# A change to a kernel

A Trainium2 kernel in Tile. Each change is traced through the code before it is run; then its result is given, and at the end why.

## The inputs

From the reference program:

~~~python
D_MODEL = 1024
BATCH = 1
SEQ = 512
DEPTH = 2
GRID_W = 64
CTX_LEN = 256
Q_BLOCK = 128
ROPE_BASE = 10000.0
EPS = 1e-6
A_HEADS = 4
A_HD = 64
A_VD = 2 * A_HD
B_HEADS = 8
B_NOPE = 64
B_ROPE = 32
B_QK = B_NOPE + B_ROPE
B_VD = 64
B_QLORA = 384
B_KVLORA = 256
POOL_WINDOWS = (2, 4, 8, 16)
POOL_GROUP = 128
C_WIDTH = len(POOL_WINDOWS) * POOL_GROUP
D_WIDTH = 512
N_BRANCH = 4
BRANCH_W = 512
D_FF = 4 * D_MODEL
IN_SIZES = (2 * A_HEADS * A_HD, 2 * A_HEADS * A_HD, A_HEADS * A_VD,
            B_QLORA, B_KVLORA, B_ROPE,
            C_WIDTH,
            D_WIDTH, D_WIDTH, D_WIDTH,
            N_BRANCH * D_MODEL)
D_IN = sum(IN_SIZES)
kernel_name = 'hybrid_parallel_gated_diffusion_block'
_drawn_inputs = setup_inputs
def setup_inputs(seed: int = 0) -> dict:
    key = jax.random.key(seed)
    ks = jax.random.split(key, 26)
    f32 = jnp.float32
    def nrm(k, shape, scale):
        return jax.random.normal(k, shape, f32) * scale
    def gain(k, shape, noise=0.05):
        return 1.0 + nrm(k, shape, noise)
    return {
        'x': nrm(ks[0], (BATCH, SEQ, D_MODEL), 1.0),
        'c': nrm(ks[1], (BATCH, D_MODEL), 1.0),
        'ctx': nrm(ks[2], (BATCH, CTX_LEN, D_MODEL), 1.0),
        'c_ctx': nrm(ks[3], (D_MODEL,), 1.0),
        'w_mod': nrm(ks[4], (DEPTH, D_MODEL, 6 * D_MODEL), D_MODEL ** -0.5),
        'b_mod': nrm(ks[5], (DEPTH, 6 * D_MODEL), 0.02),
        'g_norm1': gain(ks[6], (DEPTH, D_MODEL)),
        'g_norm2': gain(ks[7], (DEPTH, D_MODEL)),
        'w_in': nrm(ks[8], (DEPTH, D_MODEL, D_IN), D_MODEL ** -0.5),
        'gq_a': gain(ks[9], (DEPTH, A_HD)),
        'gk_a': gain(ks[10], (DEPTH, A_HD)),
        'lam_a': nrm(ks[11], (DEPTH, 4, A_HD), 0.1),
        'g_sub_a': gain(ks[12], (DEPTH, A_VD)),
        'g_cq': gain(ks[13], (DEPTH, B_QLORA)),
        'w_uq': nrm(ks[14], (DEPTH, B_QLORA, B_HEADS * B_QK), B_QLORA ** -0.5),
        'g_ckv': gain(ks[15], (DEPTH, B_KVLORA)),
        'w_ukv': nrm(ks[16], (DEPTH, B_KVLORA, B_HEADS * (B_NOPE + B_VD)), B_KVLORA ** -0.5),
        'gq_b': gain(ks[17], (DEPTH, B_QK)),
        'gk_b': gain(ks[18], (DEPTH, B_QK)),
        'w_pool': nrm(ks[19], (DEPTH, len(POOL_WINDOWS), POOL_GROUP, POOL_GROUP), POOL_GROUP ** -0.5),
        's_pool': gain(ks[20], (DEPTH, C_WIDTH), 0.1),
        'w_conv': nrm(ks[21], (DEPTH, 3, D_WIDTH), 3 ** -0.5),
        'w_branch': nrm(ks[22], (DEPTH, N_BRANCH, BRANCH_W, D_MODEL), BRANCH_W ** -0.5),
        'w_o': nrm(ks[23], (DEPTH, D_MODEL, D_MODEL), D_MODEL ** -0.5),
        'w_ff1': nrm(ks[24], (DEPTH, D_MODEL, D_FF), D_MODEL ** -0.5),
        'w_ff2': nrm(ks[25], (DEPTH, D_FF, D_MODEL), D_FF ** -0.5),
    }
def setup_inputs(seed=0):
    import zlib
    import numpy as np
    out = dict(_drawn_inputs(seed))
    spreads = {}
    factors = {'gq_a': 8.0,
     'gk_a': 8.0,
     'lam_a': 3.855,
     'g_sub_a': 4.611,
     'g_cq': 8.0,
     'g_ckv': 8.0,
     'gq_b': 8.0,
     'gk_b': 8.0}
    for name, (base, spread) in spreads.items():
        noise = np.random.default_rng([zlib.crc32(name.encode()), seed]).standard_normal(out[name].shape)
        drawn = base * np.exp(spread * noise) if base else spread * noise
        out[name] = jnp.asarray(drawn.astype(out[name].dtype))
    for name, factor in factors.items():
        out[name] = (out[name] * factor).astype(out[name].dtype)
    return out
~~~

## The kernel

This version passes the check below. Parts that the changes do not touch are left out, as marked.

~~~python
import math
from contextlib import ExitStack
import concourse.bass as bass
import concourse.tile as tile
from concourse import mybir
from concourse.masks import make_identity
from concourse._compat import with_exitstack
F32 = mybir.dt.float32
F32R = mybir.dt.float32r
I32 = mybir.dt.int32
AF = mybir.ActivationFunctionType
ALU = mybir.AluOpType
AX = mybir.AxisListType
DEPTH = 2
CT = 256
T = 768
# ... lines 17 to 29 stand in the diff
    hpool = pool("h", 16)
    gpool = pool("g", 24)
    xpool = pool("x", 8)
    wrp = pool("wr", 2)
    wpl = pool("w", 6)
# ... lines 35 to 41 stand in the diff
    psp = pool("psp", 1, space=bass.MemoryType.PSUM)
    ptp = pool("ptp", 2, space=bass.MemoryType.PSUM)
    uid = [0]
    def nm(s):
        uid[0] += 1
        return f"{s}_{uid[0]}"
    def g_tile(shape=(128, T), n="g"):
        return gpool.tile(list(shape), F32R, tag="g", name=nm(n))
    def tmp(shape=(128, 800), n="tmp"):
        return tpool.tile(list(shape), F32, tag="tmp", name=nm(n))
# ... lines 52 to 65 stand in the diff
        else:
            hi = wpl.tile([128, n], F32R, tag="w", name=nm("wh"))
            lo = wpl.tile([128, n], F32R, tag="w", name=nm("wl"))
        S.activation(hi, raw, AF.Copy)
        V.tensor_tensor(out=lo, in0=raw, in1=hi, op=ALU.subtract)
        return hi, lo
    def split_to(hi, lo, src):
# ... lines 73 to 79 stand in the diff
        V.tensor_scalar(y.bitcast(I32), v.bitcast(I32), -0.5, 1597463007.0, op0=ALU.mult, op1=ALU.add)
        for _ in range(3):
            V.tensor_tensor(out=t, in0=y, in1=y, op=ALU.mult)
            V.scalar_tensor_tensor(out=h, in0=t, scalar=-0.5, in1=v, op0=ALU.mult, op1=ALU.mult)
            V.scalar_tensor_tensor(out=y, in0=h, scalar=1.5, in1=y, op0=ALU.add, op1=ALU.mult)
        return y
# ... lines 86 to 107 stand in the diff
        V.tensor_scalar(thv, thv, 0.5, 0.5, op0=ALU.mult, op1=ALU.add)
        V.tensor_tensor(out=silu, in0=silu, in1=thv, op=ALU.mult)
    def mod_bias(l, ch, nv):
        m = mods[l][:, 8 * ch:8 * ch + 8, 0:nv]
        V.tensor_tensor(out=m, in0=m, in1=col(l, C_BM + 8 * ch, 8).unsqueeze(2).to_broadcast([128, 8, nv]), op=ALU.add)
# ... lines 113 to 124 stand in the diff
            PE.transpose(pt[:, 2 * j:2 * j + 2], row[0:2, j * 128:(j + 1) * 128], ident[0:2, 0:2])
        V.tensor_tensor(out=mods[l][:, 8 * ch:8 * ch + 8, :], in0=pt.rearrange("p (a b) -> p a b", b=2),
                        in1=col(l, C_BM + 8 * ch, 8).unsqueeze(2).to_broadcast([128, 8, 2]), op=ALU.add)
    def mod_chunk(l, ch):
        nv = 2 if l < DEPTH - 1 or ch < 2 else 1
# ... lines 130 to 142 stand in the diff
                for j in range(4):
                    PE.transpose(pt[:, j * 128:(j + 1) * 128], acc[v][:, (4 * h + j) * 128:(4 * h + j + 1) * 128], ident)
# ... lines 145 to 153 stand in the diff
            for i, (w, a) in enumerate(((wh, ah), (wh, al), (wl, ah))):
                for c0, c1, _ in segs(full):
                    PE.matmul(ps[:, CT + c0:CT + c1], lhsT=w[:, kt, col0:col0 + 128], rhs=a[:, c0:c1],
                              start=(kt == 0 and i == 0), stop=(kt == n - 1 and i == 2))
    def acc_square(x_t, ss, first, full):
        c0 = 0 if full else CT
# ... lines 160 to 165 left out
    def modnorm(l, x_t, ss, c_g, m0, full):
        t0 = 0 if full else 2
# ... lines 168 to 181 left out
        V.tensor_tensor(out=dg[:, t0:6, :], in0=ident.unsqueeze(1).to_broadcast([128, n, 128]),
                        in1=r.unsqueeze(2).to_broadcast([128, n, 128]), op=ALU.mult)
        R = mm()
        for c0, c1, _ in segs(full):
            PE.matmul(R[:, CT + c0:CT + c1], lhsT=ones, rhs=dg[:, c0 // 128:c1 // 128, :].rearrange("p a b -> p (a b)"),
                      start=True, stop=True)
        res = []
        for d in range(8):
# ... lines 190 to 195 left out
            for c0, c1, v in segs(full):
                sh = mods[l][:, 8 * m0 + d, v:v + 1]
                S.activation(hi[:, c0:c1], t[:, c0:c1], AF.Identity, bias=sh)
                V.scalar_tensor_tensor(out=lo[:, c0:c1], in0=t[:, c0:c1], scalar=sh, in1=hi[:, c0:c1].bitcast(F32),
                                       op0=ALU.add, op1=ALU.subtract)
            res.append((hi, lo))
# ... lines 202 to 212 stand in the diff
            def bc(o, n):
                return rw[:, r0 + o:r0 + o + n].unsqueeze(1).to_broadcast([128, 6, n])
            V.tensor_tensor(out=TA[:, 2 * i], in0=ra[:, 0], in1=bc(0, 64), op=ALU.mult)
            V.tensor_tensor(out=TA[:, 2 * i + 1, :, 0:32], in0=ra[:, 1, :, 0:32], in1=bc(32, 32), op=ALU.mult)
            V.tensor_tensor(out=TA[:, 2 * i + 1, :, 32:64], in0=ra[:, 1, :, 32:64], in1=bc(0, 32), op=ALU.mult)
        for i, r0 in enumerate((R_GQB + 64, R_GKB + 64)):
            def bc(o, n):
                return rw[:, r0 + o:r0 + o + n].unsqueeze(1).to_broadcast([128, 6, n])
            V.tensor_tensor(out=TB[:, 2 * i], in0=rb[:, 0], in1=bc(0, 32), op=ALU.mult)
            V.tensor_tensor(out=TB[:, 2 * i + 1, :, 0:16], in0=rb[:, 1, :, 0:16], in1=bc(16, 16), op=ALU.mult)
            V.tensor_tensor(out=TB[:, 2 * i + 1, :, 16:32], in0=rb[:, 1, :, 16:32], in1=bc(0, 16), op=ALU.mult)
        V.tensor_tensor(out=gno, in0=rw[:, R_GQB:R_GQB + 64], in1=rw[:, R_GKB:R_GKB + 64], op=ALU.mult)
        sm = st()
        for i in range(2):
            a = R_LAM + 128 * i
            V.tensor_tensor(out=rw[:, a:a + 64], in0=rw[:, a:a + 64], in1=rw[:, a + 64:a + 128], op=ALU.mult)
            V.tensor_reduce(sm[:, i:i + 1], rw[:, a:a + 64], axis=AX.X, op=ALU.add)
        S.activation(sm[:, 2:4], sm[:, 0:2], AF.Exp)
        li = 0.8 - 0.6 * math.exp(-0.3 * l)
        V.tensor_scalar(neglam, sm[:, 3:4], sm[:, 2:3], -li, op0=ALU.subtract, op1=ALU.add)
    def tokmm(ps, off, n, h, w, tt, passes_w):
        nk = len(h)
        sl = slice(tt * 128, tt * 128 + 128)
        for kt in range(nk):
# ... lines 237 to 251 left out
        res = [(g_tile(n="qkh"), g_tile(n="qkl")) for _ in range(2)]
# ... lines 253 to 285 left out
    def a_v(l, h1, hp):
        w = chunk_w(l, 4 + hp)
        res = [[None, None], [None, None]]
        for hf, tl in enumerate(halves(False)):
# ... lines 290 to 292 left out
            for hd in range(2):
                v = g_tile((128, 3, 2, 128), "va")
                src = ps[:, :768].rearrange("p (n c) -> p n c", c=256)[:, :, hd * 128:(hd + 1) * 128]
# ... lines 296 to 298 left out
    def scores(qh, ql, kh, kl, pr, t, nk):
        ps = psp.tile([128, 1024], F32, tag="s", name=nm("sc"))
# ... lines 301 to 309 stand in the diff
        S.activation(e[:, :nk], ps[:, :nk], AF.Exp, bias=s_[:, i:i + 1], accum_out=s_[:, i + 2:i + 3])
        return e
    def a_attn(l, q, k, v, head, ydr):
        t0 = 2 if l == DEPTH - 1 else 0
        ob = xt_tile(F32, (128, 6, 128), "ob")
        ms = st(16)
        r1 = st(16)
        for t in range(t0, 6):
            nk = CT if t < 2 else T
# ... lines 319 to 325 stand in the diff
            V.tensor_scalar(s_[:, 5:6], s_[:, 2:3], s_[:, 4:5], neglam, op0=ALU.mult, op1=ALU.mult)
            V.scalar_tensor_tensor(out=es[0][:, :nk], in0=es[1][:, :nk], scalar=s_[:, 5:6], in1=es[0][:, :nk],
# ... lines 328 to 331 left out
            for b0 in range(0, nt, 3):
                bn = min(3, nt - b0)
                pt = pst(bn * 128)
# ... lines 335 to 338 left out
            po = pst(256)
            for kt in range(nt):
                rhs = v[kt // 3][:, kt % 3].rearrange("p a b -> p (a b)")
                PE.matmul(po, lhsT=ph[:, kt, :], rhs=rhs, start=(kt == 0), stop=False)
# ... lines 343 to 350 stand in the diff
        r = rsqrt(ms[:, t0:6], n, 1.0 / 128)
# ... lines 352 to 365 stand in the diff
            return x[:, t0:t0 + n, a:b].unsqueeze(2).to_broadcast([128, n, g, b - a])
        V.tensor_tensor(out=rbuf[:, :, :, 0:16], in0=u[:, :, :, 16:32], in1=tb(GS, 0, 16), op=ALU.mult)
        V.tensor_tensor(out=rbuf[:, :, :, 16:32], in0=u[:, :, :, 0:16], in1=tb(GS, 16, 32), op=ALU.mult)
        V.tensor_tensor(out=u, in0=u, in1=tb(GC, 0, 32), op=ALU.mult)
        V.tensor_tensor(out=dst, in0=u, in1=rbuf, op=ALU.add)
# ... lines 371 to 377 left out
        cq = [(g_tile(n="cqh"), g_tile(n="cql")) for _ in range(3)]
# ... lines 379 to 403 left out
        ckv = [(g_tile(n="ckvh"), g_tile(n="ckvl")) for _ in range(2)]
# ... lines 405 to 429 left out
    def b_q(l, cq, g):
# ... lines 431 to 436 left out
        res = [(g_tile(n="bqh"), g_tile(n="bql")) for _ in range(4)]
        for p in range(1 if last else 0, 3):
# ... lines 439 to 451 left out
            def rb(a, n):
# ... lines 453 to 456 left out
            rope_b_apply(qn[:, :, :, 64:96], rr[:, 0], 2, 4, 0, 2 * p, rr[:, 1])
            for h2 in range(2):
# ... lines 459 to 470 stand in the diff
            return hi[:, kt * 256:(kt + 1) * 256], lo[:, kt * 256:(kt + 1) * 256]
        res = [(g_tile(n="bkh"), g_tile(n="bkl")) for _ in range(2)]
        vt = [g_tile((128, 6, 2, 64), "bv") for _ in range(2)]
        for hf, tl in enumerate(halves(False)):
            ps = mm()
            for j, tt in enumerate(tl):
                tokmm(ps, j * 256, 256, ckv, w, tt, None)
            p3 = ps[:, :768].rearrange("p (a f) -> p a f", f=128)
            sq = tmp((128, 6, 64))
            S.activation(sq, p3[:, :, 0:64], AF.Square)
            ss = st(16)
            V.tensor_reduce(ss[:, 0:6], sq, axis=AX.X, op=ALU.add)
            r = rsqrt(ss, 6, 1.0 / 64)
            kn = tmp((128, 6, 96))
            V.tensor_tensor(out=kn[:, :, 0:64], in0=p3[:, :, 0:64], in1=r.unsqueeze(2).to_broadcast([128, 6, 64]), op=ALU.mult)
            V.tensor_tensor(out=kn[:, :, 0:64], in0=kn[:, :, 0:64], in1=gno.unsqueeze(1).to_broadcast([128, 6, 64]), op=ALU.mult)
            S.activation(kn[:, :, 64:96].rearrange("p (n h) f -> p n h f", h=2),
                         krope[:, 3 * hf:3 * hf + 3, :].unsqueeze(2).to_broadcast([128, 3, 2, 32]), AF.Copy)
            for hd in range(2):
                v4 = p3.rearrange("p (n h) f -> p n h f", h=2)[:, :, hd, 64:128]
                vv = vt[hd][:, 3 * hf:3 * hf + 3]
                split_to(vv[:, :, 0, :], vv[:, :, 1, :], v4)
            for hd in range(2):
                pt = pst(384)
                for j in range(3):
                    PE.transpose(pt[:96, j * 128:(j + 1) * 128], kn[:, 2 * j + hd, :], ident)
                split_to(res[hd][0][:96, hf * 384:(hf + 1) * 384], res[hd][1][:96, hf * 384:(hf + 1) * 384], pt[:96, :])
# ... lines 498 to 504 stand in the diff
            nt = nk // 128
            nb = (nt + 2) // 3
            ph = [xt_tile(F32R, (128, 3, 256), "ph") for _ in range(nb)]
# ... lines 508 to 514 stand in the diff
                for b in range(nb):
                    bn = min(3, nt - 3 * b)
                    pt = pst(bn * 128)
# ... lines 518 to 521 left out
            po = pst(256)
            for kt in range(nt):
                for i, b in enumerate((ph, pl)):
                    PE.matmul(po, lhsT=v[:, kt].rearrange("p a b -> p (a b)"), rhs=b[kt // 3][:, kt % 3, :],
# ... lines 526 to 533 stand in the diff
    def pad_segs(full, a, b):
        return ([(0, CT, a)] if full else []) + [(CT, T, b)]
    def pool_branch(l, h1, g, ydr):
        full = l < DEPTH - 1
        wh, wl = dunit(l, g)
        ps = mm()
        dense(ps, wh, wl, 0, h1, full)
# ... lines 541 to 551 stand in the diff
        while w < 2 ** (g + 1):
# ... lines 553 to 564 left out
            ers = (784 - sh,)
# ... lines 566 to 573 stand in the diff
            split_to(dh[:, c0:c1], dl[:, c0:c1], sv)
        ps2 = mm()
        hi, lo = wload(wpool[l, :, g * 128:(g + 1) * 128], 128)
        dense(ps2, hi.unsqueeze(1), lo.unsqueeze(1), 0, [(dh, dl)], full)
# ... lines 578 to 584 stand in the diff
        wh, wl = dunit(l, 12 + i)
        ps = mm()
# ... lines 587 to 589 left out
        wh, wl = dunit(l, 8 + i)
        ps = mm()
# ... lines 592 to 600 stand in the diff
        y = tmp()
# ... lines 602 to 604 left out
        V.scalar_tensor_tensor(out=y[:, lo_:769], in0=u[:, lo_ + 1:770], scalar=wc(1), in1=y[:, lo_:769], op0=ALU.mult, op1=ALU.add)
        V.scalar_tensor_tensor(out=y[:, lo_:769], in0=u[:, lo_ + 2:771], scalar=wc(2), in1=y[:, lo_:769], op0=ALU.mult, op1=ALU.add)
        wh, wl = dunit(l, 4 + i)
        ps = mm()
# ... lines 609 to 615 stand in the diff
        wh, wl = dunit(l, 16 + 8 * n + d)
        ps = mm()
        dense(ps, wh, wl, 0, h1, full)
        gt = pdp.tile([128, T], F32, tag="pd", name=nm("gt"))
# ... lines 620 to 638 stand in the diff
        c0 = 0 if full else CT
# ... lines 640 to 652 stand in the diff
        early = [(n, d) for n in order for d in range(8)][:NG[l]]
        fill = [lambda i=i: conv_branch(l, h1, i, ydr) for i in range(4)]
        fill += [lambda g=g: pool_branch(l, h1, g, ydr) for g in range(4)]
        fill += [lambda n=n, d=d: gate_unit(l, h1, n, d, gdr) for n, d in early]
# ... lines 657 to 666 stand in the diff
            k = a_qk(l, h1, hp, 1)
            v = a_v(l, h1, hp)
# ... lines 669 to 694 stand in the diff
            ys = []
            for k in range(4):
# ... lines 697 to 707 stand in the diff
                ys.append((yh, yl))
            for dp in range(4):
# ... lines 710 to 712 left out
                for dd in range(2):
# ... lines 714 to 720 stand in the diff
                    dense(ps, wbh, wbl, dd * 128, ys, full)
                    if ni == 0:
                        acc[d] = xt_tile(n="acc")
# ... lines 724 to 729 left out
                    if ni == 3:
                        mh = g_tile(n="mh")
# ... lines 732 to 737 stand in the diff
        ss = pdp.tile([128, T], F32, tag="pd", name=nm("ss"))
        for d in range(8):
            hi, lo = wload(wo[l, d], 1024)
# ... lines 741 to 747 stand in the diff
            acc_square(x_t, ss, d == 0, full)
            x_cur.append(x_t)
        h2 = modnorm(l, x_cur, ss, C_G2, 3, full)
        acts = {}
        def ff1(f):
            hi, lo = wload(wff1[l, f], 1024)
# ... lines 754 to 758 left out
            ah = g_tile(n="ah")
# ... lines 760 to 765 stand in the diff
            ps = mm()
            dense(ps, hi.rearrange("p (k c) -> p k c", c=128), lo.rearrange("p (k c) -> p k c", c=128), 0,
                  [acts[8 * c + k] for k in range(8)], full)
# ... lines 769 to 779 stand in the diff
            if c < 3:
                for f in range(2):
# ... lines 782 to 792 stand in the diff
        return np.asarray(i[k], dtype=np.float32)
# ... lines 794 to 820 left out
        row = np.repeat(np.arange(8, dtype=np.float32), 64)
# ... lines 822 to 839 left out
def build(nc, shapes):
# ... lines 841 to 847 stand in the diff
    import concourse.bacc as _bacc
# ... lines 849 to 855 left out
~~~

## The check

Each version is built for the chip and then run in the instruction-level simulator with its race detector on. The run must end, and the outputs must be finite and agree with the reference within bounds. A version can fail by a data race, a semaphore race, a deadlock, NaN or inf, wrong values, a read of memory that it has not written, or a refusal by the build. The simulator fills memory that was never written with NaN and refuses most reads of bytes that still belong to an earlier tile. Tile gives a tile its slot at its first write; tiles of one tag take their slots in the order in which the code first writes them, while other ready work may be reordered; a deadlock over slots is found when the kernel is built.

## Change 1, to the kernel above

~~~diff
--- before.py
+++ after.py
@@ -17,13 +17,259 @@
 EPS = 1e-6
 C_BM, C_G1, C_G2, C_SP, C_WC, C_GCQ, C_GCKV, C_GS, NCOL = 0, 48, 56, 64, 68, 80, 83, 85, 86
 R_GQA, R_GKA, R_GQB, R_GKB, R_LAM, NROW = 0, 64, 128, 224, 320, 576
+LEAD = ({'A': (0.0, 0.95)},) * 2
 NG = (32, 32)
 FS = ((1, 1, 4, 4, 4, 4, 4, 4, 4, 4, 4, 4, 4, 4, 4),) * 2
+class _Rec:
+    def __init__(self, plan, eng, real):
+        self.plan, self.eng, self.real = plan, eng, real
+    def __getattr__(self, meth):
+        def f(*a, **k):
+            self.plan.rec(self.eng, getattr(self.real, meth), meth, a, k)
+        return f
+class Plan:
+    ENG = ('PE', 'ACT', 'DVE', 'POOL', 'SP')
+    def __init__(self):
+        self.ops = []
+        self.keys = []
+        self.phase_ops = {}
+        self.base = 0.0
+        self.stream = 'B'
+    def rec(self, eng, fn, meth, a, k):
+        i = len(self.ops)
+        ap0 = k['out'] if 'out' in k else a[0]
+        outs = [ap0] + ([k['accum_out']] if k.get('accum_out') is not None else [])
+        ins = [x for x in a[(0 if 'out' in k else 1):] if isinstance(x, bass.AP)]
+        ins += [v for n, v in k.items() if n not in ('out', 'accum_out') and isinstance(v, bass.AP)]
+        cost = self.cost(eng, meth, outs[0], ins, k)
+        self.ops.append([eng, fn, a, k, cost, outs, ins])
+        self.keys.append(0.0)
+        self.phase_ops.setdefault(self.stream, []).append(i)
+    def flush(self, span=None, lead=None):
+        tot = {s: sum(self.ops[i][4] for i in o if self.ops[i][0] == 'PE') for s, o in self.phase_ops.items()}
+        all_ = sum(tot.values())
+        for s, o in self.phase_ops.items():
+            t = 0.0
+            f = all_ / max(tot[s], 1.0)
+            off, sc = (lead or {}).get(s, (0.0, 1.0))
+            for i in o:
+                self.keys[i] = self.base + off * all_ + sc * t * f
+                if self.ops[i][0] == 'PE':
+                    t += self.ops[i][4]
+        self.base += all_
+        self.phase_ops = {}
+        self.stream = 'B'
+    @staticmethod
+    def free(ap):
+        n = 1
+        for _, c in ap.ap[1:]:
+            n *= c
+        return n
+    def cost(self, eng, meth, out, ins, k):
+        n = self.free(out)
+        if eng == 'PE':
+            if meth == 'transpose':
+                return 109.0 if n > 64 else 60.0
+            if ins[0].dtype == F32R:
+                return n / 2.4 + 3 if n >= 256 else 4 * n / 2.4
+            return max(853.0, 4 * n / 2.4)
+        if eng == 'ACT':
+            psum = any(x.space == bass.MemoryType.PSUM for x in ins[:1])
+            c = 0.833 * n + (52 if psum else 94)
+            c += 93.0 * (len(ins) - 1) + (93.0 if k.get('accum_out') is not None else 0)
+            return c
+        if eng == 'DVE':
+            psum = any(x.space == bass.MemoryType.PSUM for x in ins) or out.space == bass.MemoryType.PSUM
+            if meth == 'tensor_reduce':
+                return 1.04 * self.free(ins[0]) + 69
+            if meth == 'reciprocal':
+                return 6.4 * n + 69
+            if meth == 'tensor_tensor':
+                return 1.04 * n + 69
+            if meth == 'scalar_tensor_tensor':
+                return 1.04 * n + 69 + 60 * (len(ins) - 2)
+            return (1.04 if psum else 0.52) * n + 69 + 60 * (len(ins) - 1)
+        if eng == 'POOL':
+            return 1.0 * n + 80
+        return 500.0
+    @staticmethod
+    def region(ap):
+        t = ap.tensor
+        dims = list(ap.ap)
+        if ap.space == bass.MemoryType.DRAM:
+            hi = ap.offset + sum((c - 1) * s for s, c in dims) + 1
+            return 0, 1, ap.offset, hi
+        pitch = 1
+        for d in t.shape[1:]:
+            pitch *= d
+        p0, f0 = divmod(ap.offset, pitch)
+        f1 = f0 + sum((c - 1) * s for s, c in dims[1:]) + 1
+        if ap.space == bass.MemoryType.PSUM:
+            f0, f1 = f0 // 512 * 512, (f1 + 511) // 512 * 512
+        return p0, p0 + dims[0][1], f0, f1
+    def order(self):
+        import heapq
+        ops, n = self.ops, len(self.ops)
+        preds = [set() for _ in range(n)]
+        acc = {}
+        tiles = {}
+        for i, (eng, fn, a, k, cost, outs, ins) in enumerate(ops):
+            touched = set()
+            for w, aps in ((0, ins), (1, outs)):
+                for ap in aps:
+                    t = ap.tensor
+                    if not hasattr(t, 'tag'):
+                        continue
+                    nm_ = t.name
+                    r = self.region(ap)
+                    ws, rs = acc.setdefault(nm_, ([], []))
+                    for (q0, q1, g0, g1, j) in ws:
+                        if q0 < r[1] and r[0] < q1 and g0 < r[3] and r[2] < g1 and j != i:
+                            preds[i].add(j)
+                    if w:
+                        for (q0, q1, g0, g1, j) in rs:
+                            if q0 < r[1] and r[0] < q1 and g0 < r[3] and r[2] < g1 and j != i:
+                                preds[i].add(j)
+                    if nm_ not in touched:
+                        touched.add(nm_)
+                        if nm_ not in tiles:
+                            dram = ap.space == bass.MemoryType.DRAM
+                            tiles[nm_] = [None if dram else t.tag, t.tag_meta.bufs if not dram else 0, i, 0]
+                        tiles[nm_][3] += 1
+            for ap in ins:
+                if hasattr(ap.tensor, 'tag'):
+                    acc[ap.tensor.name][1].append((*self.region(ap), i))
+            for ap in outs:
+                if hasattr(ap.tensor, 'tag'):
+                    ws, rs = acc[ap.tensor.name]
+                    r = self.region(ap)
+                    if eng == 'PE':
+                        ws[:] = [x for x in ws if not (x[:4] == r)]
+                    ws.append((*r, i))
+        succ = [[] for _ in range(n)]
+        for i in range(n):
+            for j in preds[i]:
+                succ[j].append(i)
+        npred = [len(p) for p in preds]
+        tagq, tagfree, first = {}, {}, {}
+        optiles = [[] for _ in range(n)]
+        for nm_, (tag, bufs, f, c) in tiles.items():
+            if tag is None:
+                continue
+            if tag not in tagq:
+                tagq[tag] = []
+                tagfree[tag] = [0.0] * bufs
+            tagq[tag].append((f, nm_))
+            first.setdefault(f, []).append(nm_)
+        for tag in tagq:
+            tagq[tag].sort()
+            tagq[tag].reverse()
+        for i, (eng, fn, a, k, cost, outs, ins) in enumerate(ops):
+            s = set(ap.tensor.name for ap in outs + ins if hasattr(ap.tensor, 'tag'))
+            optiles[i] = [x for x in s if tiles[x][0] is not None]
+        left = {nm_: v[3] for nm_, v in tiles.items()}
+        lastuse = {}
+        ready_t = [0.0] * n
+        E = {e: j for j, e in enumerate(self.ENG)}
+        fut = [[] for _ in self.ENG]
+        rdy = [[] for _ in self.ENG]
+        tf = [0.0] * len(self.ENG)
+        dma_free = 0.0
+        res = []
+        def try_slots(i):
+            while first.get(i):
+                nm_ = first[i][-1]
+                tag = tiles[nm_][0]
+                q = tagq[tag]
+                if q[-1][1] != nm_ or not tagfree[tag]:
+                    return False
+                t = heapq.heappop(tagfree[tag])
+                ready_t[i] = max(ready_t[i], t)
+                q.pop()
+                first[i].pop()
+                if q and tagfree[tag]:
+                    wake.append(q[-1][0])
+            return True
+        wake = []
+        depok = [False] * n
+        def enqueue(i):
+            depok[i] = True
+            if try_slots(i):
+                heapq.heappush(fut[E[ops[i][0]]], (ready_t[i], i))
+        def drain():
+            while wake:
+                j = wake.pop()
+                if depok[j] and first.get(j):
+                    if try_slots(j):
+                        heapq.heappush(fut[E[ops[j][0]]], (ready_t[j], j))
+        for i in range(n):
+            if npred[i] == 0:
+                enqueue(i)
+        drain()
+        done = 0
+        while done < n:
+            best, be = None, -1
+            for e in range(len(self.ENG)):
+                if rdy[e]:
+                    c = tf[e]
+                elif fut[e]:
+                    c = max(tf[e], fut[e][0][0])
+                else:
+                    continue
+                if best is None or c < best:
+                    best, be = c, e
+            if be < 0:
+                stuck = [(t, q[-1]) for t, q in tagq.items() if q and not tagfree[t]]
+                raise RuntimeError(f'planner stuck at {done}/{n}: {stuck[:8]}')
+            while fut[be] and fut[be][0][0] <= best:
+                _, i = heapq.heappop(fut[be])
+                heapq.heappush(rdy[be], (self.keys[i], i))
+            _, i = heapq.heappop(rdy[be])
+            eng, cost = ops[i][0], ops[i][4]
+            start = best
+            tf[be] = start + cost
+            fin = start + cost
+            if eng == 'SP':
+                b = 4 * self.free(ops[i][5][0]) * ops[i][5][0].ap[0][1]
+                dma_free = max(dma_free, fin + 650) + b / 360.0
+                fin = dma_free + 900
+            res.append((start, i))
+            done += 1
+            for j in succ[i]:
+                je = ops[j][0]
+                if je == eng:
+                    lat = {'PE': 0.0, 'SP': 0.0}.get(eng, 60.0)
+                else:
+                    lat = 0.0 if eng == 'SP' else (360.0 if je == 'PE' else 180.0)
+                if fin + lat > ready_t[j]:
+                    ready_t[j] = fin + lat
+                npred[j] -= 1
+                if npred[j] == 0:
+                    enqueue(j)
+            for nm_ in optiles[i]:
+                lastuse[nm_] = max(lastuse.get(nm_, 0.0), fin)
+                left[nm_] -= 1
+                if left[nm_] == 0:
+                    tag = tiles[nm_][0]
+                    heapq.heappush(tagfree[tag], lastuse[nm_] + 150.0)
+                    if tagq[tag]:
+                        wake.append(tagq[tag][-1][0])
+            drain()
+        self.model_time = max(tf)
+        return res
+    def replay(self, tc):
+        res = sorted(self.order())
+        with tc.manual_schedule():
+            for _, i in res:
+                eng, fn, a, k = self.ops[i][:4]
+                fn(*a, **k)
 @with_exitstack
 def tile_block(ctx, tc, xT, ccol, wmod, cols, rows, wqkv, wcq, wckv, wuq, wukv, wpool,
                wdense, wbr, wo, wff1, wff2, rope_a, rope_b, edges, out):
     nc = tc.nc
-    V, S, PE = nc.vector, nc.scalar, nc.tensor
+    plan = Plan()
+    V, S, PE = _Rec(plan, 'DVE', nc.vector), _Rec(plan, 'ACT', nc.scalar), _Rec(plan, 'PE', nc.tensor)
+    G, SP = _Rec(plan, 'POOL', nc.gpsimd), _Rec(plan, 'SP', nc.sync)
     def pool(name, bufs=1, **kw):
         return ctx.enter_context(tc.tile_pool(name=name, bufs=bufs, **kw))
     cpool = pool("const")
@@ -35,7 +281,7 @@
     epool = pool("e", 3)
     tpool = pool("tmp", 4)
     pdp = pool("pd", 3)
-    stp = pool("st", 16)
+    stp = pool("st", 12)
     nwp = pool("nw", 2)
     dpool = pool("d", 1, space=bass.MemoryType.DRAM)
     pmm = pool("pmm", 2, space=bass.MemoryType.PSUM)
@@ -52,14 +298,16 @@
     def xt_tile(dt=F32, shape=(128, T), n="xx"):
         return xpool.tile(list(shape), dt, tag="x", name=nm(n))
     def st(n=16):
-        return stp.tile([128, n], F32, tag="st", name=nm("st"))
+        return stp.tile([128, n], F32, tag="st" + plan.stream, name=nm("st"))
     def mm():
         return pmm.tile([128, 1024], F32, tag="mm", name=nm("mm"))
     def pst(cols_):
+        if plan.stream == 'B':
+            return mm()[:, 0:cols_]
         return ptp.tile([128, cols_], F32, tag="pt", name=nm("pst"))
     def wload(src, n, in_g=False):
         raw = wrp.tile([128, n], F32, tag="wr", name=nm("wr"))
-        nc.sync.dma_start(raw, src)
+        SP.dma_start(raw, src)
         if in_g:
             hi = g_tile((128, n), "wgh")
             lo = g_tile((128, n), "wgl")
@@ -73,7 +321,7 @@
         S.activation(hi, src, AF.Copy)
         V.tensor_tensor(out=lo, in0=src, in1=hi, op=ALU.subtract)
     def rsqrt(ss, n, scale):
-        nw = nwp.tile([128, 4, 32], F32, tag="nw", name=nm("nw"))
+        nw = nwp.tile([128, 4, 16], F32, tag="nw" + plan.stream, name=nm("nw"))
         v, y, t, h = (nw[:, i, :n] for i in range(4))
         for a, b, s_ in ([(0, n, scale)] if isinstance(scale, float) else scale):
             V.tensor_scalar(nw[:, 0, a:b], ss[:, a:b], s_, EPS, op0=ALU.mult, op1=ALU.add)
@@ -86,22 +334,22 @@
     ident = cpool.tile([128, 128], F32, name="ident")
     make_identity(nc, ident)
     ones = cpool.tile([128, 128], F32, name="ones")
-    nc.gpsimd.memset(ones, 1.0)
+    G.memset(ones, 1.0)
     ctile = cpool.tile([128, DEPTH, NCOL], F32, name="ctile")
-    nc.sync.dma_start(ctile, cols)
+    SP.dma_start(ctile, cols)
     TA = cpool.tile([128, 4, 6, 64], F32, name="TA")
     TB = cpool.tile([128, 4, 6, 32], F32, name="TB")
     gno = cpool.tile([128, 64], F32, name="gno")
     neglam = cpool.tile([128, 1], F32, name="neglam")
     krope = cpool.tile([128, 6, 32], F32, name="krope")
     edge = cpool.tile([128, 4, 2, 8], F32, name="edge")
-    nc.sync.dma_start(edge, edges)
+    SP.dma_start(edge, edges)
     mods = [cpool.tile([128, 48, 2], F32, name=f"mod{l}") for l in range(DEPTH)]
     def col(l, c, n=1):
         return ctile[:, l, c:c + n]
     silu = cpool.tile([128, 8, 2], F32, name="silu")
     def make_silu():
-        nc.sync.dma_start(silu, ccol)
+        SP.dma_start(silu, ccol)
         th = st(16)
         thv = th.rearrange("p (a b) -> p a b", b=2)
         S.activation(thv, silu, AF.Tanh, scale=0.5)
@@ -113,12 +361,12 @@
     def mod_chunk_pe(l, ch):
         ps = mm()
         for kt in range(8):
-            raw = wrp.tile([128, 1024], F32, tag="wr", name=nm("wm"))
-            nc.sync.dma_start(raw, wmod[l, kt * 128:(kt + 1) * 128, ch * 1024:(ch + 1) * 1024])
+            raw = wpl.tile([128, 1024], F32, tag="w", name=nm("wm"))
+            SP.dma_start(raw, wmod[l, kt * 128:(kt + 1) * 128, ch * 1024:(ch + 1) * 1024])
             for h in range(2):
                 PE.matmul(ps[0:2, h * 512:(h + 1) * 512], lhsT=silu[:, kt, :], rhs=raw[:, h * 512:(h + 1) * 512],
                           start=(kt == 0), stop=(kt == 7))
-        row = wpl.tile([128, 1024], F32, tag="w", name=nm("mrow"))
+        row = wrp.tile([128, 1024], F32, tag="wr", name=nm("mrow"))
         S.activation(row[0:2, :], ps[0:2, :], AF.Copy)
         pt = pst(16)
         for j in range(8):
@@ -130,13 +378,15 @@
         acc = [wpl.tile([128, 1024], F32, tag="w", name=nm("macc")) for _ in range(nv)]
         for kt in range(8):
             raw = wrp.tile([128, 1024], F32, tag="wr", name=nm("wm"))
-            nc.sync.dma_start(raw, wmod[l, kt * 128:(kt + 1) * 128, ch * 1024:(ch + 1) * 1024])
+            SP.dma_start(raw, wmod[l, kt * 128:(kt + 1) * 128, ch * 1024:(ch + 1) * 1024])
             for v in range(nv):
                 if kt == 0:
                     V.tensor_scalar(acc[v], raw, silu[:, kt, v:v + 1], None, op0=ALU.mult)
                 else:
                     V.scalar_tensor_tensor(out=acc[v], in0=raw, scalar=silu[:, kt, v:v + 1], in1=acc[v],
                                            op0=ALU.mult, op1=ALU.add)
+            if kt < 7:
+                yield
         for v in range(nv):
             for h in range(2):
                 pt = pst(512)
@@ -145,9 +395,18 @@
                 V.tensor_reduce(mods[l][:, 8 * ch + 4 * h:8 * ch + 4 * h + 4, v],
                                 pt.rearrange("p (a b) -> p a b", b=128), axis=AX.X, op=ALU.add)
         mod_bias(l, ch, nv)
+        yield
+    modq = []
+    def mod_step(n=1):
+        for _ in range(n):
+            while modq:
+                if next(modq[0], 0) == 0:
+                    modq.pop(0)
+                    continue
+                break
     def segs(full):
         return ([(0, CT, 1)] if full else []) + [(CT, T, 0)]
-    def dense(ps, wh, wl, col0, acts, full, wcols=128):
+    def dense(ps, wh, wl, col0, acts, full):
         n = len(acts)
         for kt in range(n):
             ah, al = acts[kt]
@@ -202,11 +461,11 @@
         return res
     def tables(l):
         rw = tmp((128, NROW), "rw")
-        nc.sync.dma_start(rw, rows[l:l + 1, :].partition_broadcast(128))
+        SP.dma_start(rw, rows[l:l + 1, :].partition_broadcast(128))
         ra = tmp((128, 2, 6, 64), "ra")
-        nc.sync.dma_start(ra, rope_a)
+        SP.dma_start(ra, rope_a)
         rb = tmp((128, 2, 6, 32), "rb")
-        nc.sync.dma_start(rb, rope_b)
+        SP.dma_start(rb, rope_b)
         V.tensor_scalar(rw[:, R_GQA:R_GQA + 64], rw[:, R_GQA:R_GQA + 64], 0.125, None, op0=ALU.mult)
         V.tensor_scalar(rw[:, R_GQB:R_GQB + 96], rw[:, R_GQB:R_GQB + 96], float(96 ** -0.5), None, op0=ALU.mult)
         for i, r0 in enumerate((R_GQA, R_GKA)):
@@ -301,9 +560,9 @@
         for i, (a, b) in enumerate(((qh, kh), (qh, kl), (ql, kh))):
             for c0, c1 in ((0, min(nk, 512)), (512, nk)):
                 if c1 > c0:
-                    ins = PE.matmul(ps[:, c0:c1], lhsT=a[pr, t * 128:t * 128 + 128], rhs=b[pr, c0:c1],
-                                    start=(i == 0), stop=(i == 2))
-        return ps, ins.ins
+                    PE.matmul(ps[:, c0:c1], lhsT=a[pr, t * 128:t * 128 + 128], rhs=b[pr, c0:c1],
+                              start=(i == 0), stop=(i == 2))
+        return ps
     def softmax_exp(ps, nk, s_, i):
         V.tensor_reduce(s_[:, i:i + 1], ps[:, :nk], axis=AX.X, op=ALU.max, negate=True)
         e = epool.tile([128, T], F32, tag="e", name=nm("e"))
@@ -319,7 +578,7 @@
             s_ = st(16)
             es = []
             for j in range(2):
-                ps, _ = scores(q[0], q[1], k[0], k[1], slice(64 * j, 64 * j + 64), t, nk)
+                ps = scores(q[0], q[1], k[0], k[1], slice(64 * j, 64 * j + 64), t, nk)
                 es.append(softmax_exp(ps, nk, s_, j))
             V.reciprocal(s_[:, 4:5], s_[:, 3:4])
             V.reciprocal(r1[:, t:t + 1], s_[:, 2:3])
@@ -343,8 +602,7 @@
                 PE.matmul(po, lhsT=pl[:, kt, :], rhs=rhs, start=False, stop=(kt == nt - 1))
             S.activation(ob[:, t, :], po[:, 128:256], AF.Copy)
             V.tensor_tensor(out=ob[:, t, :], in0=po[:, 0:128], in1=ob[:, t, :], op=ALU.add)
-            jk = tmp((128, 128))
-            S.activation(jk, ob[:, t, :], AF.Square, accum_out=ms[:, t:t + 1])
+            S.activation(po[:, 128:256], ob[:, t, :], AF.Square, accum_out=ms[:, t:t + 1])
         n = 6 - t0
         V.tensor_tensor(out=ms[:, t0:6], in0=ms[:, t0:6], in1=r1[:, t0:6], op=ALU.mult)
         V.tensor_tensor(out=ms[:, t0:6], in0=ms[:, t0:6], in1=r1[:, t0:6], op=ALU.mult)
@@ -352,14 +610,14 @@
         V.tensor_tensor(out=r, in0=r, in1=r1[:, t0:6], op=ALU.mult)
         V.tensor_tensor(out=ob[:, t0:6, :], in0=ob[:, t0:6, :], in1=r.unsqueeze(2).to_broadcast([128, n, 128]), op=ALU.mult)
         li = 0.8 - 0.6 * math.exp(-0.3 * l)
-        yt = tmp()
+        yt = xt_tile(n="yt")
         for b0 in range(t0, 6, 3 if t0 == 0 else 2):
             bn = 3 if t0 == 0 else 2
             pt = pst(bn * 128)
             for b in range(bn):
                 PE.transpose(pt[:, b * 128:(b + 1) * 128], ob[:, b0 + b, :], ident)
             V.tensor_scalar(yt[:, b0 * 128:(b0 + bn) * 128], pt, col(l, C_GS), 1.0 - li, op0=ALU.mult, op1=ALU.mult)
-        nc.scalar.dma_start(ydr[0][head][:, t0 * 128:T], yt[:, t0 * 128:T])
+        SP.dma_start(ydr[0][head][:, t0 * 128:T], yt[:, t0 * 128:T])
     def rope_b_apply(dst, u, n, g, tab, t0, rbuf):
         GC, GS = TB[:, 2 * tab], TB[:, 2 * tab + 1]
         def tb(x, a, b):
@@ -459,12 +717,12 @@
                 pt = pst(512)
                 for hh in range(2):
                     for j in range(2):
-                        ins = PE.transpose(pt[:96, hh * 256 + j * 128:hh * 256 + (j + 1) * 128], qn[:, j, 2 * h2 + hh, :], ident)
+                        PE.transpose(pt[:96, hh * 256 + j * 128:hh * 256 + (j + 1) * 128], qn[:, j, 2 * h2 + hh, :], ident)
                 for hh in range(2):
                     q_ = res[2 * h2 + hh]
                     split_to(q_[0][:96, p * 256:(p + 1) * 256], q_[1][:96, p * 256:(p + 1) * 256],
                              pt[:96, hh * 256:(hh + 1) * 256])
-        return res, ins.ins
+        return res
     def b_kv(l, ckv, hp):
         hi, lo = wload(wukv[l, hp // 2, :, (hp % 2) * 512:(hp % 2 + 1) * 512], 512)
         def w(kt):
@@ -498,7 +756,7 @@
         return res, vt
     def b_attn(l, q, k, v, head, ydr):
         t0 = 1 if l == DEPTH - 1 else 0
-        yt = tmp()
+        yt = xt_tile(n="yt")
         hs = slice((head % 2) * 64, (head % 2) * 64 + 64)
         for pr in range(t0, 3):
             nk = CT if pr == 0 else T
@@ -508,7 +766,7 @@
             pl = [xt_tile(F32R, (128, 3, 256), "pl") for _ in range(nb)]
             for j in range(2):
                 s_ = st(16)
-                ps, gate = scores(q[0], q[1], k[0], k[1], slice(0, 96), 2 * pr + j, nk)
+                ps = scores(q[0], q[1], k[0], k[1], slice(0, 96), 2 * pr + j, nk)
                 e = softmax_exp(ps, nk, s_, 0)
                 V.reciprocal(s_[:, 4:5], s_[:, 2:3])
                 V.tensor_scalar(e[:, :nk], e[:, :nk], s_[:, 4:5], None, op0=ALU.mult)
@@ -526,8 +784,7 @@
                               start=(kt == 0 and i == 0), stop=(kt == nt - 1 and i == 1))
             S.activation(yt[:, pr * 256:(pr + 1) * 256], po, AF.Copy)
         for i in range(2):
-            nc.scalar.dma_start(ydr[1][head // 2][i, hs, t0 * 256:T], yt[64 * i:64 * i + 64, t0 * 256:T])
-        return gate
+            SP.dma_start(ydr[1][head // 2][i, hs, t0 * 256:T], yt[64 * i:64 * i + 64, t0 * 256:T])
     def dunit(l, ct):
         hi, lo = wload(wdense[l, ct], 1024)
         return hi.rearrange("p (k c) -> p k c", c=128), lo.rearrange("p (k c) -> p k c", c=128)
@@ -541,11 +798,11 @@
         s_ = pdp.tile([128, 800], F32, tag="pd", name=nm("pool"))
         lo_ = 0 if full else 272
         if full:
-            nc.gpsimd.memset(s_[:, 0:8], 0.0)
-            nc.gpsimd.memset(s_[:, 264:280], 0.0)
+            G.memset(s_[:, 0:8], 0.0)
+            G.memset(s_[:, 264:280], 0.0)
         else:
-            nc.gpsimd.memset(s_[:, 272:280], 0.0)
-        nc.gpsimd.memset(s_[:, 792:800], 0.0)
+            G.memset(s_[:, 272:280], 0.0)
+        G.memset(s_[:, 792:800], 0.0)
         for c0, c1, o in pad_segs(full, 8, 280):
             S.activation(s_[:, o:o + c1 - c0], ps[:, CT + c0:CT + c1], AF.Copy)
         w, end = 1, 800
@@ -566,8 +823,8 @@
         for e0 in ers:
             eR = s_[:, e0:e0 + 8]
             V.tensor_tensor(out=eR, in0=eR, in1=edge[:, g, 1, :], op=ALU.mult)
-        dh = xt_tile(F32R, n="dh")
-        dl = xt_tile(F32R, n="dl")
+        dh = wpl.tile([128, T], F32R, tag="w", name=nm("dh"))
+        dl = wpl.tile([128, T], F32R, tag="w", name=nm("dl"))
         for c0, c1, o in pad_segs(full, 8 - sh, 280 - sh):
             sv = s_[:, o:o + c1 - c0]
             V.scalar_tensor_tensor(out=sv, in0=sv, scalar=1.0 / w, in1=ps[:, CT + c0:CT + c1], op0=ALU.mult, op1=ALU.subtract)
@@ -578,7 +835,7 @@
         c0 = 0 if full else CT
         y = tmp()
         S.activation(y[:, c0:T], ps2[:, CT + c0:1024], AF.Copy, scale=col(l, C_SP + g))
-        nc.scalar.dma_start(ydr[2][g][:, c0:T], y[:, c0:T])
+        SP.dma_start(ydr[2][g][:, c0:T], y[:, c0:T])
     def conv_branch(l, h1, i, ydr):
         full = l < DEPTH - 1
         c0 = 0 if full else CT
@@ -592,9 +849,9 @@
         dense(ps, wh, wl, 0, h1, full)
         u = pdp.tile([128, 800], F32, tag="pd", name=nm("cu"))
         if full:
-            nc.gpsimd.memset(u[:, 0:1], 0.0)
-        nc.gpsimd.memset(u[:, 257:258], 0.0)
-        nc.gpsimd.memset(u[:, 770:771], 0.0)
+            G.memset(u[:, 0:1], 0.0)
+        G.memset(u[:, 257:258], 0.0)
+        G.memset(u[:, 770:771], 0.0)
         for a, b, o in pad_segs(full, 1, 258):
             V.tensor_tensor(out=u[:, o:o + b - a], in0=ps[:, CT + a:CT + b], in1=px[:, a:b], op=ALU.mult)
         lo_ = 0 if full else 257
@@ -609,7 +866,7 @@
         dense(ps, wh, wl, 0, h1, full)
         for a, b, o in pad_segs(full, 0, 257):
             V.tensor_tensor(out=y[:, o:o + b - a], in0=ps[:, CT + a:CT + b], in1=y[:, o:o + b - a], op=ALU.mult)
-            nc.scalar.dma_start(ydr[3][i][:, a:b], y[:, o:o + b - a])
+            SP.dma_start(ydr[3][i][:, a:b], y[:, o:o + b - a])
     def gate_unit(l, h1, n, d, gdr):
         full = l < DEPTH - 1
         c0 = 0 if full else CT
@@ -620,19 +877,18 @@
         S.activation(gt[:, c0:], ps[:, CT + c0:1024], AF.Tanh, scale=0.5)
         if gdr is None:
             return gt
-        nc.scalar.dma_start(gdr[n][d][:, c0:], gt[:, c0:])
-    E = mybir.EngineType
-    ctx.enter_context(tc.manual_schedule(engines={E.SP}))
+        SP.dma_start(gdr[n][d][:, c0:], gt[:, c0:])
     make_silu()
-    for ch in (1, 0):
-        mod_chunk_pe(0, ch)
+    tables(0)
     x_cur = []
     ss = pdp.tile([128, T], F32, tag="pd", name="ss0")
     for d in range(8):
         x_t = xt_tile()
-        nc.sync.dma_start(x_t, xT[d])
+        SP.dma_start(x_t, xT[d])
         acc_square(x_t, ss, d == 0, True)
         x_cur.append(x_t)
+    for ch in (1, 0):
+        mod_chunk_pe(0, ch)
     x_src = [xT[d] for d in range(8)]
     for l in range(DEPTH):
         full = l < DEPTH - 1
@@ -640,13 +896,12 @@
         ydr = [[dpool.tile([2, 128, T] if n == 1 else [128, T], F32, tag=f"y{l}{n}{k}", name=f"y{l}{n}{k}") for k in range(4)]
                for n in range(4)]
         gdr = [[dpool.tile([128, T], F32, tag=f"g{l}{n}{k}", name=f"g{l}{n}{k}") for k in range(8)] for n in range(4)]
-        tables(l)
         h1 = modnorm(l, x_cur, ss, C_G1, 0, True)
         if l > 0:
             x_src = []
             for d in range(8):
                 dt_ = dpool.tile([128, T], F32, tag=f"xs{l}{d}", name=f"xs{l}{d}")
-                nc.scalar.dma_start(dt_[:, c0:T], x_cur[d][:, c0:T])
+                SP.dma_start(dt_[:, c0:T], x_cur[d][:, c0:T])
                 x_src.append(dt_)
         x_cur = []
         order = (1, 0, 2, 3)
@@ -657,10 +912,12 @@
         nfill = len(fill)
         slots = FS[l]
         def do_fill(i):
-            with tc.high_priority(offset=-20000):
-                while fill and (nfill - len(fill)) < nfill * sum(slots[:i + 1]) / sum(slots):
-                    fill.pop(0)()
-        step = 0
+            while fill and (nfill - len(fill)) < nfill * sum(slots[:i + 1]) / sum(slots):
+                fill.pop(0)()
+                mod_step()
+        if full:
+            modq.extend([mod_chunk(l, ch) for ch in range(2, 6)])
+        plan.flush()
         qkv = []
         for hp in range(2):
             q = a_qk(l, h1, hp, 0)
@@ -669,26 +926,24 @@
             qkv += [(q[0], k[0], v[0]), (q[1], k[1], v[1])]
             do_fill(hp)
         for h in range(4):
+            plan.stream = 'A'
             a_attn(l, *qkv[h], h, ydr)
+            plan.stream = 'B'
             do_fill(2 + h)
-            if l == 0:
-                mod_chunk(0, 2 + h)
         cq, ckv = b_latent(l, h1)
         do_fill(6)
         for g in range(2):
-            if g == 0:
-                q, gate = b_q(l, cq, g)
-            else:
-                with tc.issue_after(gate):
-                    q, gate = b_q(l, cq, g)
+            q = b_q(l, cq, g)
             for i in range(2):
-                with tc.issue_after(gate):
-                    k, v = b_kv(l, ckv, 2 * g + i)
+                k, v = b_kv(l, ckv, 2 * g + i)
                 do_fill(7 + 4 * g + 2 * i)
+                plan.stream = 'A'
                 for hd in range(2):
-                    gate = b_attn(l, q[2 * i + hd], k[hd], v[hd], 4 * g + 2 * i + hd, ydr)
+                    b_attn(l, q[2 * i + hd], k[hd], v[hd], 4 * g + 2 * i + hd, ydr)
+                plan.stream = 'B'
                 do_fill(8 + 4 * g + 2 * i)
         do_fill(99)
+        plan.flush(lead=LEAD[l])
         acc = [None] * 8
         mrg = [None] * 8
         for ni, n in enumerate(order):
@@ -697,11 +952,11 @@
                 yr = tmp()
                 if n == 1:
                     y2 = tmp()
-                    nc.sync.dma_start(yr[:, c0:T], ydr[n][k][0, :, c0:T])
-                    nc.sync.dma_start(y2[:, c0:T], ydr[n][k][1, :, c0:T])
+                    SP.dma_start(yr[:, c0:T], ydr[n][k][0, :, c0:T])
+                    SP.dma_start(y2[:, c0:T], ydr[n][k][1, :, c0:T])
                     V.tensor_tensor(out=yr[:, c0:T], in0=yr[:, c0:T], in1=y2[:, c0:T], op=ALU.add)
                 else:
-                    nc.sync.dma_start(yr[:, c0:T], ydr[n][k][:, c0:T])
+                    SP.dma_start(yr[:, c0:T], ydr[n][k][:, c0:T])
                 yh = g_tile(n="yh")
                 yl = g_tile(n="yl")
                 split_to(yh[:, c0:], yl[:, c0:], yr[:, c0:T])
@@ -714,7 +969,7 @@
                     d = 2 * dp + dd
                     if (n, d) in early:
                         gt = pdp.tile([128, T], F32, tag="pd", name=nm("gt"))
-                        nc.sync.dma_start(gt[:, c0:], gdr[n][d][:, c0:])
+                        SP.dma_start(gt[:, c0:], gdr[n][d][:, c0:])
                     else:
                         gt = gate_unit(l, h1, n, d, None)
                     ps = mm()
@@ -732,6 +987,8 @@
                         ml = g_tile(n="ml")
                         split_to(mh[:, c0:], ml[:, c0:], acc[d][:, c0:])
                         mrg[d] = (mh, ml)
+        mod_step(99)
+        plan.flush()
         m2 = st(16)
         nv = 2 if full else 1
         V.tensor_scalar(m2.rearrange("p (a b) -> p a b", b=2)[:, :, 0:nv], mods[l][:, 16:24, 0:nv], 0.5, None, op0=ALU.mult)
@@ -741,7 +998,7 @@
             ps = mm()
             dense(ps, hi.rearrange("p (k c) -> p k c", c=128), lo.rearrange("p (k c) -> p k c", c=128), 0, mrg, full)
             x_t = xt_tile()
-            nc.sync.dma_start(x_t[:, c0:], x_src[d][:, c0:T])
+            SP.dma_start(x_t[:, c0:], x_src[d][:, c0:T])
             for a, b, v_ in segs(full):
                 V.scalar_tensor_tensor(out=x_t[:, a:b], in0=ps[:, CT + a:CT + b], scalar=m2[:, 2 * d + v_:2 * d + v_ + 1],
                                        in1=x_t[:, a:b], op0=ALU.mult, op1=ALU.add)
@@ -760,6 +1017,7 @@
             al = g_tile(n="al")
             split_to(ah[:, c0:], al[:, c0:], a[:, c0:T])
             acts[f] = (ah, al)
+            mod_step()
         ss = None if not full else pdp.tile([128, T], F32, tag="pd", name=nm("ss"))
         def ff2(c, d):
             hi, lo = wload(wff2[l, c, d], 1024)
@@ -769,11 +1027,15 @@
             for a, b, v_ in segs(full):
                 V.scalar_tensor_tensor(out=x_cur[d][:, a:b], in0=ps[:, CT + a:CT + b], scalar=mods[l][:, 40 + d, v_:v_ + 1],
                                        in1=x_cur[d][:, a:b], op0=ALU.mult, op1=ALU.add)
+            mod_step()
             if c == 3:
                 if full:
                     acc_square(x_cur[d], ss, d == 0, True)
                 else:
-                    nc.scalar.dma_start(out[d], x_cur[d][:, CT:])
+                    SP.dma_start(out[d], x_cur[d][:, CT:])
+        if full:
+            tables(l + 1)
+            modq.extend([mod_chunk(l + 1, ch) for ch in range(6)])
         for f in range(8):
             ff1(f)
         for c in range(4):
@@ -782,11 +1044,11 @@
                     ff1(8 * (c + 1) + f)
             for d in range(8):
                 ff2(c, d)
-                if full and c < 3 and d in (3, 7):
-                    mod_chunk(1, 2 * c + d // 4)
             if c < 3:
                 for f in range(2, 8):
                     ff1(8 * (c + 1) + f)
+        plan.flush()
+    plan.replay(tc)
 def _prep(i):
     import numpy as np
     def A(k):
@@ -841,7 +1103,7 @@
     import concourse.tile as _tile
     args = [nc.dram_tensor(f"in_{k}_dram", list(shapes[k]), F32, kind="ExternalInput").ap() for k in _ORDER]
     o = nc.dram_tensor("out_0_dram", [8, 128, 512], F32, kind="ExternalOutput").ap()
-    with _tile.TileContext(nc) as tc:
+    with _tile.TileContext(nc, schedule_with_timeline_sim=True) as tc:
         tile_block(tc, *args, o)
 def kernel(**inputs):
     import numpy as _np
~~~

### Trace

1. The hunks in order.
   - New `LEAD`, `_Rec`, `Plan`. `V, S, PE, G, SP` become recorders.
   - `stp` 16 -> 12 bufs, with tag `"st"+stream`. `nw` goes from [128,4,32] to [128,4,16], with tag `"nw"+stream`.
   - `pst` in stream B returns a slice of tag `mm`.
   - `wload` and the other printed loads go through `SP`; `memset` goes through `G`.
   - `mod_chunk_pe`: `raw` to tag `w`, `row` to tag `wr`.
   - `mod_chunk` becomes a generator stepped by `mod_step`. `dense` loses an argument.
   - `scores`, `b_q`, `b_attn` no longer return an instruction.
   - `a_attn`: the Square result goes to `po[:,128:256]`. Both `yt` go to tag `x`. `dh`, `dl` go to tag `w`.
   - Printed `nc.scalar` DMAs go to `SP`. `tables` is moved, flushes are added, and `plan.replay(tc)` comes last.
   - `TileContext` gets `schedule_with_timeline_sim=True`.

2. Recorder. `f` stores bound method and arguments and returns None. Does a printed line still use a return value? `ins.ins` is gone from `scores` and `b_q`; `q = b_q(...)` and `ps = scores(...)` match the new returns. `make_identity(nc, ident)` stays direct and is emitted before the replay, so `ident` is written before every transpose. `ones` is first touched by `G.memset`. Omitted lines cannot be checked.

3. Operand capture. `PE.matmul(ps.., lhsT=, rhs=)`: out is `a[0]`, ins come from the keywords. `S.activation(..., bias=, scale=, accum_out=)`: `accum_out` joins outs, AP bias and scale join ins. `V.tensor_scalar(out, in, ap, ...)`: positional APs after the first are ins. `V.scalar_tensor_tensor(out=...)`: all other AP keywords are ins. No access is missed in these forms.

4. Does `order()` keep every dependency? For ins it tests the earlier writers; for outs, writers and readers. PSUM ranges round to 512 words, one bank. A PE write prunes only writers with the identical region, and those are already in `preds[i]`, so the chain is transitive. Readers are never pruned. Example `dense`: kt=0, i=0, then i=1, ... up to kt=7, i=2 on one bank stay in code order, so `start` is first. DRAM tiles `ydr`, `gdr` carry `tag`, so write and reload are ordered by their offset ranges. This closes.

5. Is `sorted(res)` topological? A successor gets `ready_t >= fin + lat`, with fin = start + cost and every cost positive. Its start is therefore strictly later. A new tile's first op waits for `lastuse + 150` of a freed slot, freed only when `left` is 0. The replay thus never first-writes a tile while a needed slot has pending users.

6. Can the planner stick? Tiles of a tag are taken in first-touch code order. The earliest unscheduled op finds its tile at the queue head; it lacks a slot only if more tiles than bufs are live in code order. `try_slots` compares `q[-1][1]` with `first[i][-1]`: an op first-touching two tiles of one tag could mismatch. Printed ops first-write one tile, plus at most an `accum_out` in tag st or a ready tile, so no mismatch. Wakes occur on a freed tag and on each pop that leaves a slot free. What remains is live counts per tag.

7. Tag `mm`, 2 slots of 4 KiB = 4 banks. `psp` has 2 banks, `ptp` 2, total 8, unchanged. `mod_chunk_pe`: `ps` is fully read into `row` before `pst(16)`. `mod_chunk`: `pt` one at a time, called after a fill has returned, with no `mm` live. `b_kv`: `ps` is fully read into `kn` and `vt` before `pst(384)`. `gate_unit` empties its `ps` before the outer `ps = mm()`. These fit. `pst(512)` in `mm` stays in the tile's first bank.

8. Tag `w`, 6 slots, with `acc` now held across yields. Layer 0 fills: 4+4+32 = 40. `slots` sum to 54. `do_fill(0)` does 1 fill and `mod_step` starts chunk 2: two `w` tiles live. A fill then needs: gate 2 + 2 = 4. Pool: `wh, wl` end with the last read of `ps` weights, then `dh, dl, hi, lo` = 4, plus 2 = 6. That is exactly full and feasible. `b_kv`: `hi, lo` 2 + 2 = 4.

9. Suspicion: do `chunk_w`, `b_latent` or `b_q` hold more than four `w` tiles? `do_fill(5)` reaches 18/54*40 = 13.3, so 14 steps are done: chunk 2 took 8 and chunk 3 is at its sixth, so `acc` is live at `b_latent`. Six weight tiles in `w` there would stop the planner. `wload` has `in_g=True` for weights kept in tag `g`, and the lines that choose are left out. This stays open and cannot count as a fault.

10. Do the mod chunks finish in time? `mod_step`: a yield gives None, None == 0 is false, so it breaks; exhaustion returns 0, pops and goes on. Each chunk yields 7 + 1 = 8 times. Layer 0: 4 chunks = 32 steps within 40 fills, then `mod_step(99)` before `mods[l][:,16:24]` is read. Layer 1: 6 chunks = 48 steps; ff1 gives 32 and ff2 32, total 64. All `mods[1]` entries used, `nv` = 2 for chunks 0 and 1, are recorded before layer 1's `modnorm`.

11. Tag `x`, 8 slots. `a_attn`: `ob`, `ph`, `pl`, `yt`, with `yt` written after the t loop. `b_attn`: pr=0 has one `ph`, one `pl`; then `yt`; pr=1 and pr=2 have 2+2 plus `yt` = 5. `acc` takes its eight only after attention in code order; the last `yt` is released by its DMA. At the start eight `x_t` fill the tag, and `mod_chunk_pe` uses none. This fits.

12. Tags `st`, `nw`. `a_attn` holds `ms`, `r1`, `s_`; 12 suffices. Does any rsqrt exceed 16 columns? Printed calls use n = 6 or 4; calls in `modnorm`, `a_qk`, `b_latent`, `b_q` are left out. The printed `st()` default is 16, which agrees with the new width, but the hidden calls stay open. Space: st 16*64 = 1024 B becomes 24*64 = 1536 B; nw 2*512 = 1024 B becomes 4*256 = 1024 B. Growth is 512 B; the exact total cannot be formed because shapes of the h tiles are left out.

13. `S.activation(po[:,128:256], ob[:,t,:], AF.Square, accum_out=ms...)`. Is ScalarE output to PSUM legal? The Trainium skill's PSUM page allows ScalarE writes of 4-byte dtypes; this is F32. `po[:,128:256]` was read by the Copy into `ob`, which is earlier. VectorE reads `po[:,0:128]` in the same bank and writes `ob`, which the Square reads, so the two engines are ordered. The next user of the slot starts with transposes or `start=True`.

14. `mod_chunk_pe`: eight `raw` in `w` rotate; `row` in `wr` is written on partitions 0:2 and read as `row[0:2,...]`. No unwritten partition is read.

15. `tables(l+1)` before layer 0's ff rewrites `TA, TB, gno, neglam` in place. Their layer 0 readers are recorded earlier, so WAR edges hold them. It needs `rw, ra, rb` = 3 of 4 `tmp` slots and one `stB`. Layer 0 uses `tables(0)`, recorded before the loop. `krope` is not touched.

16. DMAs on SP. Several loads may be in flight; the Trainium skill's DMA page says DMAs through one engine are not ordered, so a reload of `ydr` needs the store's semaphore. `ydr` and `gdr` are tiles, whose dependencies Tile guards. The `b_attn` stores write halves `hs` of `ydr[1][k][i]`; two heads fill both halves before the reload of all 128 rows.

17. Streams. `plan.stream = 'A'` surrounds only attention; `do_fill` runs in B. The generator's `pst` therefore gives `mm`, never `pt`. Keys only rank ready ops, so `LEAD` cannot break order.

18. Weighing. No printed line gives a certain fault. Riskiest new access: the `acc` pair held in `w` across fills while `dh, dl, hi, lo` are live, closed at exactly 6 by step 8. Residual risks are hidden `w` use in `b_latent` or `b_q` (a planner stop), a hidden rsqrt width above 16, and the 512 B growth. The forecast is a pass.

Verdict before the run: it passes the check (chance of passing: 72 in 100).

### Result

The version deadlocked.

~~~text
DeadlockException: Deadlock detected!
Tile cu_334_497 (needed by I-4025, InstMemset from kernel.py::265) is waiting for a slot of tag 'pd' of pool 'pd' (bufs=3); all of that tag's slots are held by cu_151_314, cu_237_400, cu_318_481.
Tile wm_39_154 (needed by I-4142, InstDMACopy from kernel.py::265) is waiting for a slot of tag 'w' of pool 'w' (bufs=6); all of that tag's slots are held by wm_33_148, wm_34_149, wm_35_150, wm_36_151, wm_37_152, wm_38_153.
If the tiles on a line above must be live at the same time, raise bufs= for their tag or give some of them another tag.
  line 1114, in kernel: build(nc, {k: v.shape for k, v in d.items()})
  line 1106, in build: with _tile.TileContext(nc, schedule_with_timeline_sim=True) as tc:
~~~

## Why change 1 failed

Another version passed the same check. Against the failing version:

~~~diff
--- before.py
+++ after.py
@@ -136,6 +136,8 @@
                             dram = ap.space == bass.MemoryType.DRAM
                             tiles[nm_] = [None if dram else t.tag, t.tag_meta.bufs if not dram else 0, i, 0]
                         tiles[nm_][3] += 1
+                        if tiles[nm_][2] != i:
+                            preds[i].add(tiles[nm_][2])
             for ap in ins:
                 if hasattr(ap.tensor, 'tag'):
                     acc[ap.tensor.name][1].append((*self.region(ap), i))
@@ -161,6 +163,7 @@
                 tagfree[tag] = [0.0] * bufs
             tagq[tag].append((f, nm_))
             first.setdefault(f, []).append(nm_)
+        self.alloc = {i: [tiles[x][0] for x in v] for i, v in first.items()}
         for tag in tagq:
             tagq[tag].sort()
             tagq[tag].reverse()
@@ -259,10 +262,18 @@
         return res
     def replay(self, tc):
         res = sorted(self.order())
-        with tc.manual_schedule():
-            for _, i in res:
-                eng, fn, a, k = self.ops[i][:4]
-                fn(*a, **k)
+        prev = {}
+        info = mybir.DependencyInfo(mybir.DependencyClass.NoSync, mybir.DependencyReason.DATA)
+        for _, i in res:
+            eng, fn, a, k = self.ops[i][:4]
+            ins = fn(*a, **k).ins
+            if eng in prev:
+                tc.add_manual_dep(ins, prev[eng][1], info, reason="engine order")
+            prev[eng] = (eng, ins.name)
+            for tag in self.alloc.get(i, ()):
+                if tag in prev and prev[tag][0] != eng:
+                    tc.add_manual_dep(ins, prev[tag][1], info, reason="slot order")
+                prev[tag] = (eng, ins.name)
 @with_exitstack
 def tile_block(ctx, tc, xT, ccol, wmod, cols, rows, wqkv, wcq, wckv, wuq, wukv, wpool,
                wdense, wbr, wo, wff1, wff2, rope_a, rope_b, edges, out):
~~~

The rule comes from the code and message: the planner charges a slot only to a tile's first touch in code order, while Tile gives the slot at the first actual write.

`try_slots` acts only on `first.get(i)`, and `preds` links only overlapping regions. In `conv_branch` with `full`, `G.memset(u[:, 0:1], 0.0)` is the recorded first touch. `G.memset(u[:, 257:258], 0.0)` and `G.memset(u[:, 770:771], 0.0)` overlap nothing earlier, so they have no predecessor and no slot check. The otherwise nearly idle POOL can take them from model time 0 on, one after another. Sorted by start, they precede the work that should use `pd` first. Three `cu` tiles take its three slots and `cu_334_497` waits in a memset. The holders still need their later operations, which come after blocked work. The six `wm` tiles holding `w` are likely a consequence, through engine order behind a `pd` wait such as `ss0`'s; the message does not name that link.

`preds[i].add(tiles[nm_][2])` cures this: every later touch follows the charged one. The `NoSync` edges, with `self.alloc`, replace `manual_schedule` and hold engine order and first-write order per tag. Whether they are needed besides the first hunk is not run.

On a chip. The build stops while the instructions are being ordered, so no program exists and nothing reaches a chip.

The trace in hindsight. Step 5 went wrong: "The replay thus never first-writes a tile while a needed slot has pending users." It assumed that the operation guarded by `try_slots` is the first one emitted. Step 4 looked at overlapping accesses and closed without asking what happens to disjoint accesses of one tile. Step 6 is true of the planner, which did not stop with its own `RuntimeError`; only its last sentence, "What remains is live counts per tag", carried the error on, because Tile gives slots in the emitted order of first writes, which can differ from code order.

The printed code showed it: `enqueue(i)` runs at once when `npred[i] == 0`, and an operation absent from `first` passes `try_slots` unchecked. Tracing the three `G.memset` lines of `conv_branch` gives column ranges 0:1, 257:258 and 770:771, with no overlap. The four layer 0 calls against `pdp = pool("pd", 3)` then give the fourth waiter. Step 17's remark that keys only rank ready operations holds, but those memsets were ready from the start. Step 9's open worry about weight tiles is not the reported fault: the `w` holders are all `wm` tiles.

To carry over. When a kernel reorders its own recorded operations and models slots at each tile's first touch, check that every other write to the tile, above all disjoint memsets of padding columns, is ordered after that touch.
